# A change to a kernel

A Trainium2 kernel in raw Bass. Each change is traced through the code before it is run; then its result is given, and at the end why.

## The inputs

From the reference program:

~~~python
D_MODEL = 1024
BATCH = 1
SEQ = 256
DEPTH = 2
N_HEADS = 16
HEAD_DIM = D_MODEL // N_HEADS
N_KV_GROUPS = 4
HEADS_PER_GROUP = N_HEADS // N_KV_GROUPS
N_BRANCH = 3
CMP_LEN = 32
CMP_STRIDE = 16
CMP_HIDDEN = 4 * HEAD_DIM
SLC_LEN = 64
SLC_TOP_N = 16
WINDOW = 512
Q_BLOCK = 64
D_FF = 2816
CONV_WIDTH = 3
RMS_EPS = 1e-6
NEG_INF = -1e30
FORCE_SCORE = 1e30
GRID_W = 64
CTX_LEN = 256
N_MIXERS = 3
Q_BLOCK_2 = 128
ROPE_BASE = 10000.0
NORM_EPS = 1e-6
DIFF_DH = 64
DIFF_HEADS = D_MODEL // (2 * DIFF_DH)
GQA_DH = 128
GQA_HEADS = D_MODEL // GQA_DH
GQA_KV_HEADS = max(GQA_HEADS // 4, 1)
GQA_GROUP = GQA_HEADS // GQA_KV_HEADS
GLA_HEADS = 4
GLA_DK = D_MODEL // 2
GLA_DV = D_MODEL
GLA_DK_H = GLA_DK // GLA_HEADS
GLA_DV_H = GLA_DV // GLA_HEADS
GLA_GATE_RANK = 16
GLA_TAU = 16.0
GLA_CHUNK = 64
FFN_HIDDEN = ((8 * D_MODEL // 3 + 255) // 256) * 256
N_A = len(range(0, DEPTH, N_MIXERS))
N_B = len(range(1, DEPTH, N_MIXERS))
N_C = len(range(2, DEPTH, N_MIXERS))
def setup_inputs(seed=0):
    out = dict(first_inputs(seed))
    for name, value in second_inputs(seed + 1).items():
        if name != "x":
            out[name + "_2"] = value
    return out
def setup_inputs(seed=0):
    import zlib
    import numpy as np
    out = dict(_drawn_inputs(seed))
    spreads = {}
    factors = {'ada_b': 2.814,
     'kv_norm_g': 3.07,
     'kv_ada_b': 8.0,
     'cmp_pos': 3.199,
     'ada_b_2': 5.0,
     'norm1_g_2': 8.0,
     'norm2_g_2': 8.0,
     'diff_q_norm_2': 8.0,
     'diff_k_norm_2': 8.0,
     'diff_lambda_q1_2': 64.0,
     'diff_lambda_k1_2': 64.0,
     'diff_lambda_q2_2': 8.0,
     'diff_lambda_k2_2': 8.0,
     'diff_subln_2': 8.0,
     'gqa_q_norm_2': 8.0,
     'gqa_k_norm_2': 8.0}
    for name, (base, spread) in spreads.items():
        noise = np.random.default_rng([zlib.crc32(name.encode()), seed]).standard_normal(out[name].shape)
        drawn = base * np.exp(spread * noise) if base else spread * noise
        out[name] = jnp.asarray(drawn.astype(out[name].dtype))
    for name, factor in factors.items():
        out[name] = (out[name] * factor).astype(out[name].dtype)
    return out
~~~

## The kernel

This version passes the check below. Parts that the changes do not touch are left out, as marked.

~~~python
from contextlib import ExitStack, contextmanager
import concourse.bass as bass
import numpy as np
from concourse import mybir
F32 = mybir.dt.float32
F32R = mybir.dt.float32r
ALU = mybir.AluOpType
ACT = mybir.ActivationFunctionType
AX_X = mybir.AxisListType.X
P = 128
D = 1024
KC = D // P
SEQ = 256
FF = 2816
FC = FF // P
UNIT = 2048
WCOL = UNIT // KC
RING = 3
ADA_RING = 2
EPS = 1e-6
DH = 64
# ... lines 22 to 27 left out
MASKED = -1e30
GELU_SCALE = (2.0 / np.pi) ** 0.5
GRID_W = 64
# ... lines 31 to 36 stand in the diff
        self.marks = {}
        self.now = {}
    def done(self, ins, sem, label=None, by=1):
        ins.then_inc(sem, by)
        self.now[sem.name] = self.now.get(sem.name, 0) + by
        if label is not None:
            assert label not in self.marks, label
            self.marks[label] = self.now[sem.name]
    def at(self, label):
        return 1 if self.known is None else self.known[label]
def trace(nc, t, io, out, stop):
    ctx = ExitStack()
    with ctx:
        def sb(name, shape, dt=F32):
            return ctx.enter_context(nc.sbuf_tensor(name, shape, dt))
        def sem(name):
            return ctx.enter_context(nc.semaphore(name))
        stage = sb("stage", [P, RING, UNIT])
        w_hi = sb("w_hi", [P, RING, UNIT], F32R)
        w_lo = sb("w_lo", [P, RING, UNIT], F32R)
        ada = sb("ada", [P, ADA_RING, UNIT])
        xs = sb("xs", [P, 4, D])
        h_hi = sb("h_hi", [P, KC * 512], F32R)
        h_lo = sb("h_lo", [P, KC * 512], F32R)
# ... lines 61 to 66 left out
        cols = sb("cols", [P, 512])
        modv = sb("modv", [P, 32, 16])
        modc = sb("modc", [P, 3, 16])
        ada_row = sb("ada_row", [P, 512])
        sel = sb("sel", [P, 4])
        cond = sb("cond", [P, 2, KC, 32])
        stat = sb("stat", [P, 32])
        w2 = sb("w2", [P, 4, DH])
# ... lines 75 to 79 left out
        w_landed = [sem(f"w_landed{i}") for i in range(RING)]
        ada_landed = [sem(f"ada_landed{i}") for i in range(ADA_RING)]
        hi_done = sem("hi_done")
        lo_done = sem("lo_done")
        w_used = sem("w_used")
        ada_used = sem("ada_used")
        ada_rowed = sem("ada_rowed")
        ada_sum = sem("ada_sum")
        ada_col = sem("ada_col")
        part_done = [sem(f"part_done{i}") for i in range(3)]
        silu_done = sem("silu_done")
        mid_done = sem("mid_done")
        mhi_done = sem("mhi_done")
# ... lines 93 to 98 stand in the diff
        dve_s = sem("dve_s")
        act_s = sem("act_s")
        pool_s = sem("pool_s")
        stored = sem("stored")
        class Sub:
            pass
        col_at = {}
        pieces = []
        ncol = 0
        for name in ("ada_b", "kv_ada_b", "ada_b_2", "norm_g", "kv_norm_g", "norm1_g_2", "norm2_g_2",
                     "a_conv", "c", "c_2", "c_ctx_2", "cmp_pos", "diff_subln_2"):
            n = int(np.prod(io[name].shape)) // P
            flat = io[name]
# ... lines 112 to 121 left out
                flat = flat.rearrange("a b c (r q) -> (a b c r) q", q=P)
            col_at[name] = ncol
            pieces.append((ncol, n, flat))
# ... lines 125 to 131 stand in the diff
            if v < 11:
                return col_at["kv_ada_b"] + (v - 9) * KC
            if v < 20:
                return col_at["ada_b"] + (v - 2) * KC
            return col_at["ada_b_2"] + (v - 20) * KC
        def ada_src(v):
            if v < 9:
                return io["ada_w"][0], v
            if v < 11:
                return io["kv_ada_w"], v - 9
            if v < 20:
                return io["ada_w"][1], v - 11
            return io["ada_w_2"][(v - 20) // 6], (v - 20) % 6
# ... lines 145 to 151 stand in the diff
                     ks=[3, 4, 5, 6, 7, 0, 1, 2] if kind == "diff" else list(range(KC)), w_in=w_in, w_out=w_out, T=T, v=N["vec"], nvec=nvec, v0=v0, u=N["unit"], c=N["chunk"],
                     b=N["bstep"], sc=N["silu"], sb=list(N["step"]), g_pre=g_pre, g_post=g_post, weight=weight,
                     post=g_post is not None, units=steps * parts, bsteps=bsteps)
            N["unit"] += steps * parts + bsteps
            N["vec"] += nvec
            N["chunk"] += 2 * steps if kind in ("ffn", "conv") else 0
            N["bstep"] += bsteps
            if kind == "ffn":
                N["silu"] += 2 * steps
            for q in range(parts if kind in ("ffn", "conv") else 0):
                N["step"][q] += steps
            subs.append(s)
        subs = []
        half, one = 0.5, 1.0
        add("ffn", io["ffn_w_in"][0, 0], io["ffn_w_out"][0, 0], 256, 5, 0, norm_col(0, 0, 0), norm_col(0, 0, 1), half, 11, 2, 11)
        add("conv", io["a_w_in"][0], io["a_w_out"][0], 256, 4, 3, norm_col(0, 1, 0), norm_col(0, 1, 1), one, 4, 3, 4)
        add("ffn", io["ffn_w_in"][0, 1], io["ffn_w_out"][0, 1], 256, 5, 6, norm_col(0, 2, 0), norm_col(0, 2, 1), half, 11, 2, 11)
        add("kv", io["kv_w"], None, 256, 0, 9, col_at["kv_norm_g"], None, one, 6, 1, 0)
        add("ffn", io["ffn_w_in"][1, 0], io["ffn_w_out"][1, 0], 256, 5, 11, norm_col(1, 0, 0), norm_col(1, 0, 1), half, 11, 2, 11)
        add("nsa", io["b_w_in"][0], io["b_w_out"][0], 256, 0, 14, norm_col(1, 1, 0), norm_col(1, 1, 1), one, 5, 1, 4)
        add("ffn", io["ffn_w_in"][1, 1], io["ffn_w_out"][1, 1], 256, 5, 17, norm_col(1, 2, 0), norm_col(1, 2, 1), half, 11, 2, 11)
# ... lines 173 to 179 stand in the diff
            while prev >= 0 and (not subs[prev]["bsteps"] or tt >= subs[prev]["Td"] // P):
                prev -= 1
            return None if prev < 0 else (f"s{prev}", "x", tt, 1)
        n_units = subs[-1]["u"] + subs[-1]["units"] + subs[-1]["bsteps"]
# ... lines 184 to 187 left out
        def for_b(eng, s, f):
            if s["bsteps"] == FC // 2:
                for j in range(RING):
                    f(j, None)
                with eng.Fori(1, 3) as i:
                    for j in range(RING):
                        f(j, i)
                for j in range(3 * RING, s["bsteps"]):
                    f(j, None)
            else:
                for j in range(s["bsteps"]):
# ... lines 199 to 204 stand in the diff
        flat_gate = gate_b[:, :, :].rearrange("p c d -> p (c d)")
        flat_diag = diag[:, :, :].rearrange("p h d -> p (h d)")
        flat_ada = ada[:, :, :].rearrange("p s n -> p (s n)")
        flat_astat = astat[:, :, :, :].rearrange("p b k r -> p (b k r)")
        class Wide:
            def __init__(w, s):
                w.diff = s["kind"] == "diff"
                w.dh = 64 if w.diff else 128
                w.hh = WCOL // w.dh
                w.rope = io["rope64"] if w.diff else io["rope128"]
# ... lines 215 to 230 left out
            def nat(w, n):
                return mid[:, 8192 + n % 2 * D:8192 + n % 2 * D + w.tiles(n) * WCOL]
# ... lines 233 to 281 left out
        def h_at(buf, s, k, tt, n=1):
# ... lines 283 to 293 left out
        at = [KEEP]
# ... lines 295 to 312 left out
        qT = mid[:, 2048:4096].rearrange("p (c t) -> p c t", c=KC)
# ... lines 314 to 320 left out
        def _(sp):
            def load_unit(u, src, k, i=None, per=0, n=None):
                s = u % RING
                if u >= RING or i is not None:
                    sp.wait_ge(lo_done, u - RING + 1 + (0 if i is None else i * per))
                dst = stage[:, s, 0:k * (n or UNIT // k)].rearrange("p (k n) -> p k n", k=k)
                sp.dma_start(dst, src).then_inc(w_landed[s], 16)
            def load_vec(v, src, j, half, i=None):
# ... lines 329 to 335 stand in the diff
                    c0 = j * D if i is None else i * D + j * D
                    a = src[q * 2 * P:(q + 1) * 2 * P, bass.ds(c0, D)].rearrange("(k p) n -> p k n", p=P)
                    sp.dma_start(ada[:, s, :].rearrange("p (k n) -> p k n", k=2), a).then_inc(ada_landed[s], 16)
            def col_unit(w, c0):
                return w[:, bass.ds(c0, WCOL)].rearrange("(k p) n -> p k n", p=P)
# ... lines 341 to 343 left out
            for at, rows, flat in pieces:
                done = 0
                while done < rows:
                    k = min(rows - done, P - (at + done) % P)
                    r = (at + done) % P
                    c = (at + done) // P * P
                    sp.dma_start(diag[r:r + k, 0, c:c + P], flat[done:done + k, :]).then_inc(rows_landed, 16)
# ... lines 351 to 365 stand in the diff
            cmp_late = []
            late = []
            def single_vec(v):
                for w in late:
                    load_vec(w, *ada_src(w), 1)
                late.clear()
                if v is not None:
                    load_vec(v, *ada_src(v), 0)
                    late.append(v)
            def load_tables(s):
                w = Wide(s)
                prev = subs[s["n"] - 1]
                sp.wait_ge(pe_s, t.at((f"s{prev['n']}", "gate", prev["Td"] // 256 - 1, 1)))
                for k in range(2):
                    sp.dma_start(flat_diag[:, k * 256:k * 256 + 2 * w.dh].rearrange("p (t d) -> p t d", t=2),
                                 w.rope[k].rearrange("(t p) d -> p t d", p=P)).then_inc(tables_landed, 16)
                for k in range(2):
                    src = io[w.norms[k]][0].partition_broadcast(P).unsqueeze(1).broadcast_to([P, w.hh, w.dh])
                    sp.dma_start(flat_diag[:, 512 + k * 256:768 + k * 256].rearrange("p (h d) -> p h d", d=w.dh),
                                 src).then_inc(tables_landed, 16)
                if w.diff:
                    for k, name in enumerate(("q1", "k1", "q2", "k2")):
                        sp.dma_start(lam_in[:, k, :], io[f"diff_lambda_{name}_2"][0].partition_broadcast(P)).then_inc(lam_landed, 16)
            def b_units(s, u):
                def one_unit(j, i):
                    r0 = j * 2 * P if i is None else i * (RING * 2 * P) + j * 2 * P
                    load_unit(u + j, row_unit(s["w_out"], r0), 2, i, RING)
                    if j == 1 and i is None:
                        single_vec(None)
                for_b(sp, s, one_unit)
            for s in subs:
                u = s["u"]
                if s["kind"] == "ffn":
                    src, j0 = ada_src(s["v"]) if s["nvec"] else (None, 0)
                    def block3(k0, i):
# ... lines 401 to 420 stand in the diff
                            u += 1
                        single_vec(s["v"] + k)
                    b_units(s, u)
                elif s["kind"] in ("kv", "nsa", "diff", "gqa"):
                    if s["kind"] in ("diff", "gqa"):
                        load_tables(s)
                    for k in range(s["units"]):
                        if s["kind"] == "nsa" and k == 4:
                            load_unit(u + k, s["w_in"][:, D:D + 48].rearrange("(k p) n -> p k n", p=P), KC, n=48)
                        else:
                            load_unit(u + k, col_unit(s["w_in"], k * WCOL), KC)
                    if s["kind"] == "kv":
# ... lines 433 to 436 left out
            for tt in range(2):
                sp.wait_ge(dve_s, t.at(x_mark(len(subs), tt)))
                sp.dma_start(out[0, tt * P:(tt + 1) * P, :], xs[:, tt, :]).then_inc(stored, 16)
            sp.wait_ge(stored, 32)
# ... lines 441 to 497 left out
        def _(act):
            a = nc.scalar
            def split(n, i=None, per=0):
                if i is None and n >= n_units:
                    return
                s = n % RING
                k = 0 if i is None else i * per
                act.wait_ge(w_landed[s], 16 * (n // RING + 1) + (0 if i is None else i * (16 * per // RING)))
                if n >= RING or i is not None:
                    act.wait_ge(w_used, n - RING + 1 + k)
                a.copy(w_hi[:, s, :], stage[:, s, :]).then_inc(hi_done, 1)
            def mid_split(s, j, i=None, first=False):
                T = s["Td"]
                o = s["slots"]
                slot = j % RING
                c = 2 * j * T if i is None else i * (2 * RING * T) + 2 * j * T
                k = 0 if i is None else i * RING
# ... lines 515 to 517 left out
                elif j >= RING or i is not None:
                    act.wait_ge(w_used, u - RING + 1 + k)
# ... lines 520 to 525 left out
                elif s["kind"] not in ("ffn", "conv"):
                    act.wait_ge(act_s, t.at((f"s{s['n']}", "o")))
                elif i is None:
                    act.wait_ge(mid_done, s["c"] + (2 * j + 2 if j < RING else 2 * s["bsteps"]))
# ... lines 530 to 540 left out
                t.done(a.activation(st(0, tt, 3), st(0, tt, 1), ACT.Sqrt, scale=1.0 / D, bias=st(0, tt, 2)), act_s, (tag, "root", tt))
            def x_norm(prev, s, tt):
# ... lines 543 to 549 stand in the diff
                for h in range(2):
                    if mark is not None:
                        act.wait_ge(dve_s, t.at((mark[0], "x", tt, h)))
                    t.done(a.activation(junk(h), xs[:, tt, h * 512:(h + 1) * 512], ACT.Square, accum_out=st(1, tt, h)),
                           act_s, (tag, "xss", tt, h))
                act.wait_ge(dve_s, t.at((tag, "xmean0", tt)))
                act.wait_ge(act_s, t.at((tag, "xss", tt, 1)))
                t.done(a.activation(st(1, tt, 3), st(1, tt, 1), ACT.Sqrt, scale=1.0 / D, bias=st(1, tt, 2)), act_s, (tag, "xroot", tt))
                act.wait_ge(dve_s, t.at((tag, "rstd", tt)))
                t.done(a.activation(xn(tt)[:, 512:1024], xs[:, tt, 512:1024], ACT.Copy, scale=st(1, tt, 4)), act_s, (tag, "xnb", tt))
# ... lines 560 to 568 left out
            def first_half(prev, s):
                for tt in (2, 3):
                    x_norm(prev, s, tt)
                for k in s["ks"][0:5]:
                    hi_pair(s, k, 1)
            def boundary(prev, s):
# ... lines 575 to 579 left out
                nu = s["u"]
                if n_prev:
                    split(nu)
# ... lines 583 to 588 stand in the diff
                for tt in range(n_prev):
                    y_stats(prev, tt)
                    if tt == n_prev - 1 and s["T"] == 512:
                        act.wait_ge(w_used, nu)
                        for k in s["ks"][5:] if early_half(s) else s["ks"][0:2]:
                            hi_pair(s, k, s["cs"][0])
                    x_norm(prev, s, tt)
# ... lines 596 to 605 left out
                if n_prev:
                    split(nu + 1)
# ... lines 608 to 683 left out
            def wide_act(s, tag):
# ... lines 685 to 688 left out
                for n in range(s["units"] + 1):
                    if n < s["units"]:
                        split(u + n + AHEAD)
                        nt = w.tiles(n)
                        halves = (1, 0) if w.diff and n == 0 else range(nt // 2)
                        for half in halves:
# ... lines 695 to 700 left out
                            else:
                                c0 = (n - w.nk) * WCOL
                                dst = w.v[:, 2 * half:2 * half + 2, c0:c0 + WCOL]
                                b = b.rearrange("p (k c) -> p k c", k=2)
                            t.done(a.copy(dst, b), act_s, (tag, "ev", n, half))
                        if n < w.nk:
# ... lines 707 to 709 left out
                            t.done(a.activation(w.sq[:, 0:nt * WCOL], w.nat(n), ACT.Square), act_s, (tag, "sq", n))
# ... lines 711 to 714 left out
                    if 0 <= i < w.nk:
                        act.wait_ge(pe_s, t.at((tag, "ut", i)))
# ... lines 717 to 723 stand in the diff
                    diff_act(s, tag, w)
                else:
# ... lines 726 to 783 left out
            act.wait_ge(dve_s, t.at("cols"))
            act.wait_ge(pool_s, t.at("ones"))
# ... lines 786 to 795 stand in the diff
                    boundary(subs[si - 1] if si else None, s)
                if s["kind"] == "ffn":
                    table(ACT.Silu)
                u, c = s["u"], s["c"]
                T = s["T"]
                if s["kind"] == "ffn":
                    def step(j, i=None):
                        per = 6
                        split(u + 2 * j + 2, i, per)
# ... lines 805 to 813 left out
                        split(u + 2 * j + 3, i, per)
                    for_steps(act, s, lambda j0, i: [step(j, i) for j in range(3)])
                    step(9)
                    if T == 256:
                        mid_split(s, 0)
                    step(10)
                elif s["kind"] == "conv":
                    for j in range(4):
                        for q in range(3):
                            split(u + 3 * j + q + 2)
                    mid_split(s, 0)
                elif s["kind"] == "kv":
# ... lines 826 to 845 left out
                nxt = subs[si + 1] if si + 1 < len(subs) else None
# ... lines 847 to 850 left out
        def _(dve):
            v = nc.vector
            def split(n, i=None, per=0):
                if i is None and n >= n_units:
                    return
                s = n % RING
                dve.wait_ge(hi_done, n + 1 + (0 if i is None else i * per))
                v.tensor_tensor(w_lo[:, s, :], stage[:, s, :], w_hi[:, s, :].bitcast(F32), ALU.subtract).then_inc(lo_done, 1)
            def mid_split(s, j, i=None):
                T = s["Td"]
# ... lines 861 to 864 left out
                dve.wait_ge(mhi_done, s["b"] + j + 1 + (0 if i is None else i * RING))
                v.tensor_tensor(h_lo[:, r], mid[:, bass.ds(c, 2 * T)], h_hi[:, r].bitcast(F32), ALU.subtract).then_inc(mlo_done, 1)
            def vec_row(vi, i=None):
                dve.wait_ge(ada_used, (rv(vi) + 1) * VEC_UNITS + (0 if i is None else i * VEC_UNITS))
                v.tensor_copy(ada_row[:, :], bank[4][:, :]).then_inc(ada_rowed, 1)
            def vec_col(vi, i=None):
                dve.wait_ge(ada_sum, rv(vi) + 1 + (0 if i is None else i))
# ... lines 872 to 880 left out
                ins.then_inc(ada_col, 1)
            def mod_in(s, tag):
                dve.wait_ge(ada_col, rv(s["v0"] + 1) + 1)
                for st in range(s["T"] // 256):
                    g = cols[:, s["g_pre"]:s["g_pre"] + 8]
                    t.done(v.scalar_tensor_tensor(out=modc[:, s["A"], 8 * st:8 * st + 8], in0=modv[:, s["v0"] + 1, 8 * st:8 * st + 8],
                                                  scalar=1.0, in1=g, op0=ALU.add, op1=ALU.mult), dve_s, (tag, "A", st))
# ... lines 888 to 918 left out
            def x_norm(s, tt, meanwhile=()):
                tag = f"s{s['n']}"
                for f in meanwhile[0:1]:
                    f()
                mean(1, tt, (tag, "xss", tt, 0), (tag, "xmean0", tt))
                for f in meanwhile[1:]:
                    f()
                inverse(1, tt, (tag, "xroot", tt), (tag, "rstd", tt))
                t.done(v.tensor_scalar(xn(tt)[:, 0:512], xs[:, tt, 0:512], st(1, tt, 4), None, ALU.mult), dve_s, (tag, "xn", tt))
            def affine(s, k, tt, src_tag):
                tag = f"s{s['n']}"
                dve.wait_ge(pe_s, t.at((src_tag, "tr", tt, k // 4)))
                if s["A"]:
                    if tt:
                        dve.wait_ge(pool_s, t.at((tag, "lo", group_of(s, k, 0), 0)))
                    else:
                        dve.wait_ge(pool_s, t.at((src_tag, "lo", group_of(subs[s["n"] - 1], k, 0), 0)))
                        dve.wait_ge(pool_s, t.at((src_tag, "lo", group_of(subs[s["n"] - 1], k, 1), 1)))
                t.done(v.tensor_scalar(h32(s, k, tt), xt(s, tt, k), modc[:, s["A"], k:k + 1], modv[:, s["v0"], k:k + 1], ALU.mult, ALU.add),
                       dve_s, (tag, "h32", k, tt))
            def affine_pair(s, k, c):
# ... lines 940 to 944 left out
                t.done(v.tensor_scalar(h32_pair(k), xt_pair(c, k), modc[:, s["A"], 8 * c + k:8 * c + k + 1],
                                       modv[:, s["v0"], 8 * c + k:8 * c + k + 1], ALU.mult, ALU.add), dve_s, (tag, "h32", k, c))
            def first_half(s):
                mod_in(s, f"s{s['n']}")
                for tt in (2, 3):
                    x_norm(s, tt)
                for k in s["ks"]:
                    affine_pair(s, k, 1)
            def boundary(prev, s):
# ... lines 954 to 959 left out
                nu = s["u"]
                one = [lambda k=k, tt=tt: affine(s, k, tt, tag) for tt in range(2) for k in range(KC)]
                pair = [lambda k=k, c=c: affine_pair(s, k, c) for c in (s["cs"][1:] if early_half(s) else s["cs"]) for k in s["ks"]]
# ... lines 963 to 970 stand in the diff
                    y_update(prev, tt)
                    if s["T"] == 256:
                        x_norm(s, tt, one[0:4] if tt == 1 else ())
                    elif n_prev == 2:
                        x_norm(s, tt)
                    else:
                        x_norm(s, tt, pair[0:2] if tt == 2 else pair[2:4] if tt == 3 else ())
                if n_prev:
                    for f in one[4:] if s["T"] == 256 else pair if n_prev == 2 else pair[4:]:
                        f()
                    split(nu + 1)
            def gate(s, tag, st):
                if st == 0:
                    dve.wait_ge(ada_col, rv(s["v0"] + 2) + 1)
                gv = modv[:, s["v0"] + 2, 8 * st:8 * st + 8]
                if s["post"]:
                    t.done(v.scalar_tensor_tensor(out=modc[:, 2, 8 * st:8 * st + 8], in0=gv, scalar=s["weight"],
                                                  in1=cols[:, s["g_post"]:s["g_post"] + 8], op0=ALU.mult, op1=ALU.mult), dve_s, (tag, "G", st))
# ... lines 989 to 996 left out
            def kv_dve(s, tag):
                u = s["u"]
                for n in range(6):
                    split(u + n + AHEAD)
                    if n < 2 and s["n"] + 1 < len(subs):
                        for k in range(KC):
                            affine(subs[s["n"] + 1], k, n, tag)
# ... lines 1004 to 1011 left out
                for kv in range(2):
                    for c in range(16):
                        dve.wait_ge(dve_s, t.at((tag, "ev", kv, 1)))
                        src = kc2[:, kv, :, 2 * c:2 * c + CMP_STRIDE * (N_CMP - 1) + 1:CMP_STRIDE]
                        col = col_at["cmp_pos"] + kv * 16 + c
# ... lines 1017 to 1026 stand in the diff
                dve.wait_ge(dve_s, t.at((tag, "poly")))
                t.done(v.tensor_tensor(hx3, hx3, hx, ALU.mult), dve_s, (tag, "gin"))
                dve.wait_ge(act_s, t.at((tag, "tanh")))
                v.scalar_tensor_tensor(out=gT, in0=hx2, scalar=1.0, in1=hx, op0=ALU.add, op1=ALU.mult).then_inc(ada_col, 1)
            def nsa_dve(s, tag):
                u = s["u"]
                for n in range(5):
                    split(u + n + AHEAD)
                dve.wait_ge(pool_s, t.at(("distances", 1)))
                dve.wait_ge(act_s, t.at((tag, "gexp")))
                t.done(v.tensor_scalar(gsig[:, :, :], gsig[:, :, :], 1.0, None, ALU.add), dve_s, (tag, "g1"))
# ... lines 1038 to 1040 left out
                for J in range(len(jobs) + 1):
                    if J < len(jobs):
# ... lines 1043 to 1048 left out
                        for r in range(R):
                            slope = 2.0 ** (-8.0 * (g * R + r + 1) / HEADS)
                            sc = bank[2 * b + r % 2][:, r // 2 * 256:r // 2 * 256 + nk]
                            ins = v.scalar_tensor_tensor(out=probs[b][:, r, 0:nk], in0=d, scalar=slope, in1=sc, op0=ALU.mult, op1=ALU.add)
# ... lines 1053 to 1079 left out
            def wide_dve(s, tag):
# ... lines 1081 to 1083 left out
                dve.wait_ge(tables_landed, 64 if w.diff or subs[0]["kind"] == "gqa" else 128)
# ... lines 1085 to 1148 left out
            def diff_dve(s, tag, w):
# ... lines 1150 to 1179 left out
                t.done(v.tensor_scalar(ada_row[:, 32:64], ada_row[:, 0:32], 1.0 / P, EPS, ALU.mult, ALU.add), dve_s, (tag, "omean"))
# ... lines 1181 to 1202 left out
                        dve.wait_ge(dve_s, t.at((tag, "inv", i)))
                        t.done(v.tensor_scalar(probs_g[b], probs_g[b], astat[:, b, 3, 0:1], None, ALU.mult), dve_s, (tag, "p", i))
# ... lines 1205 to 1215 stand in the diff
                    if not early_half(s):
                        mod_in(s, tag)
                    if s["kind"] == "kv" and si + 1 < len(subs):
                        mod_in(subs[si + 1], f"s{si + 1}")
                    boundary(subs[si - 1] if si else None, s)
                u, c, T = s["u"], s["c"], s["T"]
                if s["kind"] == "ffn":
                    def step(j, i=None):
                        split(u + 2 * j + 2, i, 6)
                        split(u + 2 * j + 3, i, 6)
# ... lines 1226 to 1232 left out
                            o = (2 * j + q) * T if i is None else i * (6 * T) + (2 * j + q) * T
                            v.tensor_tensor(mid[:, bass.ds(o, T)], silu_t[:, q, 0:T], bank[2 + q][:, 0:T], ALU.mult).then_inc(mid_done, 1)
# ... lines 1235 to 1243 stand in the diff
                        if j == 10 and T == 256:
# ... lines 1245 to 1251 stand in the diff
                        gate(s, tag, 0)
                        gate(s, tag, 1)
                elif s["kind"] == "conv":
                    w0 = col_at["a_conv"]
                    for j in range(4):
                        split(u + 3 * j + 2)
                        split(u + 3 * j + 3)
                        split(u + 3 * j + 4)
                        if j == 3:
                            gate(s, tag, 0)
                        for q in range(2):
# ... lines 1263 to 1278 left out
                            w = lambda m: cols[:, w0 + m * KC + k:w0 + m * KC + k + 1]
# ... lines 1280 to 1311 left out
                nxt = subs[si + 1] if si + 1 < len(subs) else None
# ... lines 1313 to 1315 left out
        def _(pe):
            m = nc.tensor
            def vec_acc(vi, half, i=None):
                b = 0 if vi < 20 else 1
                for q in (2 * half, 2 * half + 1):
                    n = rv(vi) * VEC_UNITS + q
                    s = n % ADA_RING
                    pe.wait_ge(ada_landed[s], 16 * (n // ADA_RING + 1) + (0 if i is None else i * (16 * VEC_UNITS // ADA_RING)))
# ... lines 1324 to 1329 left out
                    ins.then_inc(ada_used, 1)
            def vec_sum(vi, i=None):
                k = 0 if i is None else i
                if vi or i is not None:
                    pe.wait_ge(ada_col, rv(vi) + k)
                pe.wait_ge(ada_rowed, rv(vi) + 1 + k)
                for c in range(4):
                    ins = m.matmul(bank[5][:, 4 * c:4 * c + 4], ada_row[:, c * P:(c + 1) * P], sel[:, :], start=True, stop=True)
                ins.then_inc(ada_sum, 1)
# ... lines 1339 to 1352 left out
            def turn(s, tt):
                tag = f"s{s['n']}"
                for h in range(2):
                    pe.wait_ge(*((act_s, t.at((tag, "xnb", tt))) if h else (dve_s, t.at((tag, "xn", tt)))))
                    for k in range(4 * h, 4 * h + 4):
                        ins = m.transpose(xt(s, tt, k), xn(tt)[:, k * P:(k + 1) * P], ident[:, :])
                    t.done(ins, pe_s, (tag, "tr", tt, h))
# ... lines 1360 to 1365 left out
            def down(s, tag, vec, after, after_s):
                T = s["Td"]
# ... lines 1368 to 1371 left out
                if vec is None:
                    pe.wait_ge(ada_col, rv(s["v"] + s["nvec"] - 1) + 1)
# ... lines 1374 to 1381 left out
                def products(j, i, tt, kcs=(0, 1), halves=((0, 1),)):
                    slot, ms = (u + j) % RING, j % RING
                    for hs in halves:
                        for kc in kcs:
                            first = i is None and j == 0 and kc == 0
# ... lines 1387 to 1397 left out
                def step(j, i):
# ... lines 1399 to 1404 left out
                if vec is not None:
# ... lines 1406 to 1410 left out
                    pe.wait_ge(ada_col, rv(vec) + 1)
# ... lines 1412 to 1435 left out
            def rows_product(s, tag, dst, slot, tt, width, first):
                T, ks = s["T"], s["ks"]
                if first and T == 512 and tt // 2 == s["cs"][0]:
                    pe.wait_ge(pool_s, t.at(lo_mark(s, ks[-1], tt // 2)))
                for k in ks:
                    if first:
# ... lines 1442 to 1448 left out
            def kv_pe(s, tag):
                u, T = s["u"], s["T"]
                for n in range(6):
                    pe.wait_ge(lo_done, u + n + 1)
                    for q in range(2):
# ... lines 1454 to 1457 left out
                        if n in (3, 5):
                            ins = rows_product(s, tag, bank[2 * (n % 2)][:, q * 256:(q + 1) * 256], (u + n) % RING, q, WCOL, False)
                            if q:
                                ins.then_inc(w_used, 1)
                        else:
                            ins = cols_product(s, bank[2 * (n % 2) + q], (u + n) % RING, q, n == 0 and q == 0)
                            if q:
                                ins.then_inc(w_used, 1)
# ... lines 1466 to 1472 stand in the diff
                    if q == 0 and s["n"] + 1 < len(subs):
                        pe.wait_ge(pool_s, t.at(lo_mark(subs[s["n"] + 1], KC - 1)))
                    for c in range(KC):
                        for hc in range(2):
                            ins = m.matmul(bank[4 + hc][:, kv * NB:(kv + 1) * NB],
                                           ada[:, n % ADA_RING, c * 256 + hc * P:c * 256 + (hc + 1) * P],
# ... lines 1479 to 1485 stand in the diff
                                 start=(hc == 0), stop=(hc == 1), tile_position=(0, 64 * half))
                for g in range(GROUPS):
                    for hc in range(2):
                        ins = m.matmul(bank[5][0:N_CMP, g * DH:(g + 1) * DH], gT[:, hc, NB + g * N_CMP:NB + (g + 1) * N_CMP],
                                       w2[:, 2 + hc, :], start=(hc == 0), stop=(hc == 1))
                t.done(ins, pe_s, (tag, "kc"))
                pe.wait_ge(act_s, t.at((tag, "kept")))
            def nsa_pe(s, tag):
                u, T = s["u"], s["T"]
                for n in range(4):
                    pe.wait_ge(lo_done, u + n + 1)
                    for q in range(2):
                        if n >= 2:
                            pe.wait_ge(act_s, t.at((tag, "ev", n - 2, q)))
                        ins = cols_product(s, bank[2 * (n % 2) + q], (u + n) % RING, q, n == 0 and q == 0)
# ... lines 1501 to 1506 left out
                for tt in range(2):
                    ins = rows_product(s, tag, bank[0][:, 48 * tt:48 * tt + 48], (u + 4) % RING, tt, 48, False)
# ... lines 1509 to 1550 left out
            def wide_pe(s, tag):
# ... lines 1552 to 1586 left out
                for J in range(len(jobs) + 3):
# ... lines 1588 to 1610 left out
                    if 0 <= J - 3:
# ... lines 1612 to 1616 left out
                        for kt in range(4 - k0):
                            fl = dict(start=(kt == 0), stop=(kt == 3 - k0))
# ... lines 1619 to 1640 left out
            for b in range((ncol + P - 1) // P):
                rows = min(P, ncol - b * P)
                ins = m.transpose(bank[0][:, b * P:b * P + rows], diag[0:rows, 0, b * P:(b + 1) * P], ident[0:rows, 0:rows])
# ... lines 1644 to 1650 stand in the diff
            def fills(s):
# ... lines 1652 to 1662 stand in the diff
                    for part in range(parts):
                        n = u + parts * j + part
                        pe.wait_ge(lo_done, n + 1 + k * parts)
                        for q in range(2):
                            if s["kind"] == "ffn":
# ... lines 1668 to 1676 left out
                            ins = cols_product(s, bank[banks[part] + q], n % RING, q, first and part == 0 and q == 0)
# ... lines 1678 to 1681 left out
                early = s["kind"] == "ffn" and T == 256
                if s["kind"] == "ffn":
# ... lines 1684 to 1708 stand in the diff
                    for j in range(4):
                        if j:
# ... lines 1711 to 1717 left out
                elif s["kind"] == "kv":
# ... lines 1719 to 1724 left out
                if s["kind"] in ("ffn", "conv") and not early:
                    for k in range(s["Td"] // 256):
                        gate(s, tag, k)
                nxt = subs[si + 1] if si + 1 < len(subs) else None
                n_tiles = s["Td"] // P
# ... lines 1730 to 1736 stand in the diff
                        vec_acc(nxt["v"], 0)
                    if not early_half(nxt):
                        turn(nxt, n_tiles - 1)
    return t
NAMES = ["x", "c", "ada_w", "ada_b", "norm_g", "ffn_w_in", "ffn_w_out", "a_w_in", "a_conv", "a_w_out", "kv_norm_g",
         "kv_ada_w", "kv_ada_b", "kv_w", "cmp_pos", "cmp_w1", "cmp_w2", "b_w_in", "b_w_out", "c_2", "ctx_2", "c_ctx_2",
         "ada_w_2", "ada_b_2", "norm1_g_2", "norm2_g_2", "ffn_w_gu_2", "ffn_w_down_2", "diff_w_in_2", "diff_w_out_2",
# ... lines 1744 to 1753 left out
def program(nc, shapes, marks):
    io = {n: nc.dram_tensor(f"in_{n}", shapes[n], F32, kind="ExternalInput").ap() for n in NAMES + ["rope64", "rope128"]}
    out = nc.dram_tensor("out_0", (1, SEQ, D), F32, kind="ExternalOutput").ap()
    return trace(nc, Tally(marks), io, out, STOP).marks
# ... lines 1758 to 1769 left out
~~~

## The check

Each version is built for the chip and then run in the instruction-level simulator with its race detector on. The run must end, and the outputs must be finite and agree with the reference within bounds. A version can fail by a data race, a semaphore race, a deadlock, NaN or inf, wrong values, a read of memory that it has not written, or a refusal by the build. The simulator fills memory that was never written with NaN and refuses most reads of bytes that still belong to an earlier tile.

## Change 1, to the kernel above

~~~diff
--- before.py
+++ after.py
@@ -31,6 +31,7 @@
 LAMBDA_INIT = 0.2
 AHEAD = 2
 VEC_UNITS = 4
+CMP_AT = 16
 class Tally:
     def __init__(self, marks=None):
         self.known = marks
@@ -93,6 +94,7 @@
         mlo_done = sem("mlo_done")
         rows_landed = sem("rows_landed")
         x_landed = sem("x_landed")
+        late_landed = sem("late_landed")
         tables_landed = sem("tables_landed")
         lam_landed = sem("lam_landed")
         pe_s = sem("pe_s")
@@ -125,7 +127,7 @@
             ncol += n
         assert ncol <= 512
         def rv(v):
-            return v if v < 17 else v + 1
+            return v if v < CMP_AT else v + 1
         def bias_col(v):
             if v < 9:
                 return col_at["ada_b"] + v * KC
@@ -145,7 +147,7 @@
         def norm_col(layer, sub, which):
             return col_at["norm_g"] + ((layer * 3 + sub) * 2 + which) * KC
         plan = [("prologue",)]
-        N = dict(unit=0, vec=3, chunk=0, bstep=0, silu=0, step=[0, 0, 0])
+        N = dict(unit=0, vec=2, chunk=0, bstep=0, silu=0, step=[0, 0, 0])
         def add(kind, w_in, w_out, T, nvec, v0, g_pre, g_post, weight, steps, parts, bsteps, Td=None):
             hb, slots = (2048, 0) if len(subs) in (4, 5, 6) else (0, 0 if (Td or T) == 512 else 2048)
             s = dict(n=len(subs), kind=kind, Td=Td or T, hb=hb, slots=slots, A=1 if len(subs) == 4 else 0, xb=0 if T == 256 and len(subs) not in (3, 4) else 4, cs=(1, 0) if kind == "diff" else (0, 1),
@@ -173,7 +175,7 @@
         add("diff", io["diff_w_in_2"][0], io["diff_w_out_2"][0], 512, 0, 20, col_at["norm1_g_2"], None, one, 12, 1, 4)
         add("ffn", io["ffn_w_gu_2"][0], io["ffn_w_down_2"][0], 512, 5, 23, col_at["norm2_g_2"], None, one, 11, 2, 11)
         add("gqa", io["gqa_w_in_2"][0], io["gqa_w_out_2"][0], 512, 0, 26, col_at["norm1_g_2"] + KC, None, one, 6, 1, 4, Td=256)
-        add("ffn", io["ffn_w_gu_2"][1], io["ffn_w_down_2"][1], 256, 0, 29, col_at["norm2_g_2"] + KC, None, one, 11, 2, 11)
+        add("ffn", io["ffn_w_gu_2"][1], io["ffn_w_down_2"][1], 256, 1, 29, col_at["norm2_g_2"] + KC, None, one, 11, 2, 11)
         subs = subs[:stop]
         def x_mark(si, tt):
             prev = si - 1
@@ -199,6 +201,8 @@
                     f(j, None)
         def y_bank(T, tt, h):
             return bank[(4 + 2 * tt + h) % 8]
+        def has_vec(s, i):
+            return s["nvec"] == 5 or s["nvec"] == 1 and i is None
         def unit_part(s, tag, n, q):
             return (w_used, s["u"] + n + 1) if q else (pe_s, t.at((tag, "pu", n)))
         nsa_jobs = [(g, tt, br, N_CMP if br == 0 else (tt + 1) * P) for g in range(GROUPS) for tt in range(2) for br in (1, 2, 0)]
@@ -329,7 +333,7 @@
                 for q in (2 * half, 2 * half + 1):
                     n = rv(v) * VEC_UNITS + q
                     s = n % ADA_RING
-                    if v == 27 and i is None:
+                    if v == subs[7]["v"] and i is None:
                         sp.wait_ge(pe_s, t.at(("ada", "free")))
                     if n >= ADA_RING or i is not None:
                         sp.wait_ge(ada_used, n - ADA_RING + 1 + (0 if i is None else i * VEC_UNITS))
@@ -351,15 +355,16 @@
                     n += 16
                     done += k
             t.marks["small_rows"] = n
-            sp.dma_start(w2[:, :, :], io["cmp_w2"].rearrange("k (h p) d -> p (k h) d", p=P)).then_inc(x_landed, 16)
             sp.dma_start(xs[:, 0:2, :], io["x"][0].rearrange("(t p) d -> p t d", p=P)).then_inc(x_landed, 16)
-            sp.dma_start(xs[:, 2:4, :], io["ctx_2"][0].rearrange("(t p) d -> p t d", p=P)).then_inc(x_landed, 16)
-            for v in range(3):
-                load_vec(v, *ada_src(v), 0)
-                load_vec(v, *ada_src(v), 1)
+            load_vec(0, *ada_src(0), 0)
+            for k in range(RING):
+                load_unit(k, subs[0]["w_in"][:, k % 2 * FF + k // 2 * WCOL:k % 2 * FF + (k // 2 + 1) * WCOL].rearrange("(k p) n -> p k n", p=P), KC)
+            load_vec(0, *ada_src(0), 1)
+            load_vec(1, *ada_src(1), 0)
+            load_vec(1, *ada_src(1), 1)
             def load_cmp(kv):
                 for q in range(2):
-                    n = 17 * VEC_UNITS + 2 * kv + q
+                    n = CMP_AT * VEC_UNITS + 2 * kv + q
                     sp.wait_ge(ada_used, n - ADA_RING + 1)
                     src = io["cmp_w1"][kv][q * D:(q + 1) * D, :].rearrange("(c p) h -> p c h", p=P)
                     sp.dma_start(ada[:, n % ADA_RING, :].rearrange("p (c h) -> p c h", c=KC), src).then_inc(ada_landed[n % ADA_RING], 16)
@@ -401,20 +406,24 @@
                         for k in range(3):
                             c0 = k * WCOL if i is None else i * (3 * WCOL) + k * WCOL
                             c1 = FF + k * WCOL if i is None else i * (3 * WCOL) + (FF + k * WCOL)
-                            load_unit(u + 2 * k, col_unit(s["w_in"], c0), KC, i, 6)
-                            load_unit(u + 2 * k + 1, col_unit(s["w_in"], c1), KC, i, 6)
+                            if i is not None or u + 2 * k >= RING:
+                                load_unit(u + 2 * k, col_unit(s["w_in"], c0), KC, i, 6)
+                            if i is not None or u + 2 * k + 1 >= RING:
+                                load_unit(u + 2 * k + 1, col_unit(s["w_in"], c1), KC, i, 6)
                             if i is None and cmp_late:
                                 load_cmp(cmp_late.pop())
-                            if k < 2 and s["nvec"]:
+                            if k < 2 and has_vec(s, i):
                                 load_vec(s["v"], src, j0, k, i)
                     for_steps(sp, s, block3)
                     for k in (9, 10):
                         load_unit(u + 2 * k, col_unit(s["w_in"], k * WCOL), KC)
                         load_unit(u + 2 * k + 1, col_unit(s["w_in"], FF + k * WCOL), KC)
-                        if s["nvec"]:
+                        if s["nvec"] == 5:
                             single_vec(s["v"] + k - 6)
                     b_units(s, u + 22)
                 elif s["kind"] == "conv":
+                    sp.dma_start(w2[:, :, :], io["cmp_w2"].rearrange("k (h p) d -> p (k h) d", p=P)).then_inc(late_landed, 16)
+                    sp.dma_start(xs[:, 2:4, :], io["ctx_2"][0].rearrange("(t p) d -> p t d", p=P)).then_inc(late_landed, 16)
                     for k in range(4):
                         for part in (1, 2, 0):
                             load_unit(u, col_unit(s["w_in"], part * D + k * WCOL), KC)
@@ -543,7 +552,10 @@
                 tag = f"s{s['n']}"
                 mark = x_mark(s["n"], tt)
                 if mark is None:
-                    act.wait_ge(x_landed, 48)
+                    if tt < 2:
+                        act.wait_ge(x_landed, 16)
+                    else:
+                        act.wait_ge(late_landed, 32)
                     if prev:
                         act.wait_ge(mid_done, prev["c"] + 2 * FC // 2)
                         act.wait_ge(w_used, prev["u"] + prev["units"])
@@ -583,6 +595,8 @@
                 else:
                     for tt in range(2):
                         x_norm(prev, s, tt)
+                    split(nu)
+                    split(nu + 1)
                     for tt in range(2):
                         for k0, n in groups(s, tt):
                             hi(s, k0, n, tt)
@@ -717,7 +731,7 @@
                         for c in range(2):
                             k = w.tiles(i) * P
                             if w.diff and i == 0 and c == 0:
-                                act.wait_ge(ada_used, (rv(26) + 1) * VEC_UNITS)
+                                act.wait_ge(ada_used, (rv(s["v"] - 1) + 1) * VEC_UNITS)
                             ins = a.copy(w.dest(i, c), bank[4 + c][:, 0:k])
                         t.done(ins, act_s, (tag, "evu", i))
                 if w.diff:
@@ -786,10 +800,7 @@
             for b, name in enumerate(("c", "c_2")):
                 a.activation(cond[:, b, :, 0], cols[:, col_at[name]:col_at[name] + KC], ACT.Silu)
             t.done(a.activation(cond[:, 1, :, 1], cols[:, col_at["c_ctx_2"]:col_at["c_ctx_2"] + KC], ACT.Silu), act_s, "cond")
-            split(0)
-            split(1)
             table(ACT.Sqrt)
-            act.wait_ge(x_landed, 48)
             for si, s in enumerate(subs):
                 tag = f"s{si}"
                 if s["A"] == 0:
@@ -963,8 +974,7 @@
                 if n_prev:
                     split(nu)
                 else:
-                    for tt in range(2):
-                        x_norm(s, tt)
+                    dve.wait_ge(dve_s, t.at((tag, "A", 0)))
                     for f in one:
                         f()
                 for tt in range(n_prev):
@@ -1017,10 +1027,10 @@
                         ins = v.tensor_scalar(blk[:, kv, c, :].rearrange("p (g n) -> p g n", g=GROUPS), src,
                                               cols[:, col:col + 1], None, ALU.add)
                     t.done(ins, dve_s, (tag, "blk", kv))
-                dve.wait_ge(ada_sum, 18)
+                dve.wait_ge(ada_sum, CMP_AT + 1)
                 v.tensor_copy(hx[:, 0, :], bank[4][:, 0:2 * NB])
                 v.tensor_copy(hx[:, 1, :], bank[5][:, 0:2 * NB]).then_inc(ada_rowed, 1)
-                dve.wait_ge(ada_rowed, 18)
+                dve.wait_ge(ada_rowed, CMP_AT + 1)
                 t.done(v.tensor_tensor(hx2, hx, hx, ALU.mult), dve_s, (tag, "sq"))
                 dve.wait_ge(dve_s, t.at((tag, "sq")))
                 t.done(v.tensor_scalar(hx3, hx2, 0.044715, 1.0, ALU.mult, ALU.add), dve_s, (tag, "poly"))
@@ -1205,11 +1215,13 @@
             for b in range((ncol + P - 1) // P):
                 dve.wait_ge(pe_s, t.at("cols_t"))
             t.done(v.tensor_copy(cols[:, 0:ncol], bank[0][:, 0:ncol]), dve_s, "cols")
-            for vi in range(3):
+            for tt in range(2):
+                x_norm(subs[0], tt)
+            split(0)
+            split(1)
+            for vi in range(2):
                 vec_row(vi)
                 vec_col(vi)
-            split(0)
-            split(1)
             for si, s in enumerate(subs):
                 tag = f"s{si}"
                 if s["A"] == 0:
@@ -1235,9 +1247,9 @@
                     def block3(j0, i):
                         for j in range(3):
                             step(j, i)
-                            if j == 1 and s["nvec"]:
+                            if j == 1 and has_vec(s, i):
                                 vec_row(s["v"], i)
-                        if s["nvec"]:
+                        if has_vec(s, i):
                             vec_col(s["v"], i)
                     for_steps(dve, s, block3)
                     for j in (9, 10):
@@ -1245,7 +1257,7 @@
                             gate(s, tag, 0)
                             mid_split(s, 0)
                         step(j)
-                        if s["nvec"]:
+                        if s["nvec"] == 5:
                             vec_row(s["v"] + j - 6)
                             vec_col(s["v"] + j - 6)
                     if T == 512:
@@ -1466,7 +1478,7 @@
                             else:
                                 t.done(ins, pe_s, (tag, "pu", n))
                 for q in range(VEC_UNITS):
-                    n = 17 * VEC_UNITS + q
+                    n = CMP_AT * VEC_UNITS + q
                     kv = q // 2
                     pe.wait_ge(ada_landed[n % ADA_RING], 16 * (n // ADA_RING + 1))
                     pe.wait_ge(dve_s, t.at((tag, "blk", kv)))
@@ -1479,7 +1491,8 @@
                                            blk[:, kv, q % 2 * KC + c, :], start=(q % 2 == 0 and c == 0), stop=(q % 2 == 1 and c == KC - 1))
                     ins.then_inc(ada_used, 1)
                 m.matmul(bank[6][0:64, 0:64], ones[:, 0:64], ones[:, 0:64], start=True, stop=True).then_inc(ada_sum, 1)
-                pe.wait_ge(ada_col, 18)
+                pe.wait_ge(ada_col, CMP_AT + 1)
+                pe.wait_ge(late_landed, 32)
                 for half in range(2):
                     for hc in range(2):
                         m.matmul(bank[6 + half][64 * half:64 * half + 64, 0:NB], w2[:, hc, :], gT[:, hc, 0:NB],
@@ -1644,7 +1657,10 @@
             t.done(ins, pe_s, "cols_t")
             pe.wait_ge(act_s, t.at("cond"))
             pe.wait_ge(pool_s, t.at(("sel", 3, 1)))
-            for vi in range(3):
+            pe.wait_ge(dve_s, t.at("cols"))
+            for tt in range(2):
+                turn(subs[0], tt)
+            for vi in range(2):
                 vec_acc(vi, 0)
                 vec_acc(vi, 1)
                 vec_sum(vi)
@@ -1652,11 +1668,6 @@
                 return s is not None and s["n"] > 0 and s["nvec"] > 0 and s["xb"] == 0
             for si, s in enumerate(subs):
                 tag = f"s{si}"
-                if si == 0:
-                    pe.wait_ge(dve_s, t.at("cols"))
-                    pe.wait_ge(ada_col, 3)
-                    for tt in range(2):
-                        turn(s, tt)
                 u, c, T = s["u"], s["c"], s["T"]
                 def up_step(j, i, parts, banks, first, also=None):
                     k = 0 if i is None else i * 3
@@ -1684,25 +1695,25 @@
                     def block3(j0, i):
                         for j in range(3):
                             first = i is None and j == 0
-                            if j < 2 and s["nvec"] and not first:
+                            if j < 2 and has_vec(s, i) and not first:
                                 vec_acc(s["v"], j, i)
                             up_step(j, i, 2, (0, 2), first,
                                     {(0, 0): (lambda: vec_acc(s["v"], 0),)} if first and s["nvec"] and not fills(s) else None)
-                        if s["nvec"]:
+                        if has_vec(s, i):
                             vec_sum(s["v"], i)
                     for_steps(pe, s, block3)
                     v9, v10 = s["v"] + 3, s["v"] + 4
                     also = {}
-                    if s["nvec"]:
+                    if s["nvec"] == 5:
                         vec_acc(v9, 0)
                     up_step(9, None, 2, (0, 2), False)
-                    if s["nvec"]:
+                    if s["nvec"] == 5:
                         vec_acc(v9, 1)
                         also[0, 1] = (lambda: vec_sum(v9), lambda: vec_acc(v10, 0))
                     if early:
                         also[1, 0] = (lambda: gate(s, tag, 0),)
                     up_step(10, None, 2, (0, 2), False, also)
-                    if s["nvec"] and not early:
+                    if s["nvec"] == 5 and not early:
                         vec_acc(v10, 1)
                         vec_sum(v10)
                 elif s["kind"] == "conv":
@@ -1730,7 +1741,7 @@
                 def after(tt):
                     if nxt and n_tiles == 4 and tt >= 2:
                         turn(nxt, tt - 2)
-                down(s, tag, s["v"] + 4 if early and s["nvec"] else None, after, nxt)
+                down(s, tag, s["v"] + 4 if early and s["nvec"] == 5 else None, after, nxt)
                 if nxt:
                     turn(nxt, n_tiles - 2)
                     if fills(nxt):
~~~

### Trace

1. The diff, in order.
- `CMP_AT = 16`; `rv` shifts at 16, not 17; new semaphore `late_landed`.
- `N["vec"]` starts at 2; the last ffn gets `nvec` 1; `has_vec` is added.
- The `("ada","free")` gate moves from v 27 to `subs[7]["v"]`.
- SP prologue: x alone on `x_landed`, vectors 0 and 1, units 0..2 early; `load_cmp` renumbered.
- SP ffn loop skips units below RING; `w2` and ctx load in conv on `late_landed`.
- ACT: waits 16 or `late_landed` 32; `split(0)`, `split(1)` move after x_norm; the diff wait becomes relative.
- DVE: x_norm and splits move ahead of two vectors; cmp counts change; vec guards.
- PE: turns move before two vectors; cmp counts; `late_landed` wait; guards on `nvec == 5`.

2. Numbering. nvec over subs 0..10 is 5,4,5,0,5,0,5,0,5,0,1. With a start of 2: ffn0 2..6, conv 7..10, ffn2 11..15, kv v=16, ffn4 16..20, nsa v=21, ffn6 21..25, diff v=26, ffn8 26..30, gqa v=31, ffn10 31. All of 0..31 occur once. Positions: rv 0..15, cmp at 16, then rv(16)=17 to rv(31)=32. The sequence is gapless.

3. Is every vector ready for its consumer? ffn0 needs 0,1 in `mod_in` (prologue) and 2 in `gate` (its own first block; wait `rv(2)+1`=3). conv 3,4,5 come from ffn0; ffn2 6,7,8 from ffn0 and conv; kv 9,10 from conv; ffn4 11..13 from ffn2; nsa 14,15 from ffn2 and 16 from ffn4; ffn6 17..19 from ffn4; diff 20..22 from ffn4 and ffn6; ffn8 23..25 from ffn6; gqa 26..28 from ffn8; ffn10 29,30 from ffn8 and 31 from itself. All precede use.

4. The loop walks three consecutive vectors from one matrix, `c0 = i * D + j * D`, with `b = 0 if vi < 20 else 1` fixed at the start. Blocks: 2-4 in `ada_w[0]`; 11-13 in `ada_w[1]` columns 0-2; 16-18 columns 5-7; 21-23 in `ada_w_2[0]` 1-3; 26-28 in `ada_w_2[1]` 0-2. None straddles a matrix or 20. Singles 19 and 20 each take their own b. `bias_col` steps KC per vector in the same matrices. Closed.

5. Compression slot: n = 64..67, same ring parity as the former 68..71. Before it `ada_sum`, `ada_rowed` and `ada_col` stand at 16; the dummy matmul brings `ada_sum` to 17, hx brings `ada_rowed` to 17, gT brings `ada_col` to 17. The waits are `CMP_AT + 1` = 17. ffn4's `vec_sum(16)` waits `ada_col` >= rv(16) = 17. The chain meets exactly.

6. Prologue deadlock? PE needs (xn,0), (xnb,0) before vec_acc(0). DVE `x_norm(subs[0])` needs ACT's xss and xroot. ACT waits `x_landed` 16, which the x DMA alone raises. ACT's x_norm does not wait for any vector. Then ACT `split(0)` needs `w_landed[0]` 16; unit 0 is issued on SP after n=0 and n=1, neither of which waits (`n >= ADA_RING` false). DVE `split(0)` waits `hi_done` 1, raised after ACT's x_norms. SP's n=2 waits `ada_used` 1, from PE, whose path needs, of SP's loads, only ones already issued. No cycle appears.

7. Units: k=0 column 0, k=1 column FF, k=2 column WCOL, the same as loop units u, u+1, u+2. The loop skips exactly those at i None for u=0; unit 3 then waits `lo_done` 1. Later subs have u >= 3, so nothing is skipped.

8. PE turn before the vectors writes the transposed x; s0 has `xb` 0, and bank 0 was read by the cols copy. `pe.wait_ge(dve_s, t.at("cols"))` now stands ahead of the turns. The vectors go to `bank[4]` and `bank[5]`. Removed `pe.wait_ge(ada_col, 3)`: the turn does not read modv, and DVE's affine needs A, covered by `mod_in` waiting rv(1)+1 = 2 and the added wait on (tag,"A",0). It also waits for the "tr" mark in `affine`. Closed.

9. Who covers ctx and w2 now? Tiles 2,3 of xs are first read by ACT in diff's x_norm, mark None, waiting `late_landed` 32, both DMAs' full total. DVE reads them after ACT's xss and xroot. w2 is read by PE after `pe.wait_ge(late_landed, 32)`. The Trainium skill's DMA page says a shared semaphore is ambiguous below the total; here only the total is awaited. A leftover wait on `x_landed` 48 would stall, but none is printed.

10. ffn10 with nvec 1: `fills` is now true (n=10, xb 0), so after gqa PE runs `vec_acc(31, 0)` into bank 4 following `turn(nxt, 0)`. gqa's y tile 0 lies in banks 4,5; the turn waits for xn 0, which DVE writes after `y_update(prev, 0)`. The bank is free. n=128,129: SP waits `ada_used` 127 and 128, reached by ffn8's last vector (n=127). Units u, u+1 ahead on SP need at most `lo_done` u-1, met inside gqa. No stall.

11. The rest of ffn10: j=0 first skips the also entry since `fills`; j=1 runs `vec_acc(31,1)`; DVE `vec_row` at j=1 waits `ada_used` 132; `vec_sum` waits `ada_col` 32 and `ada_rowed` 33; `vec_col` brings `ada_col` to 33. Loop trips with i set do nothing, on SP, DVE and PE alike. Gate waits rv(31)+1 = 33. `down` gets None and waits rv(31+1-1)+1 = 33, so banks 4,5 are drained before y overwrites them. Steps 9 and 10 are guarded on 5 on all three engines.

12. Does vector 31's load overwrite ada while gqa uses it? The load may land while gqa is still running, since the units before it only need splits. The printed user of ada there is diff: the `w.diff` guard on `ada_used`, and the untagged ("ada","free") mark. `Wide` placement is left out. By size gqa needs q 2048, k 1024 and v 1024 columns, which does not force a spill. No printed line puts gqa data in ada.

13. diff: `rv(25)+1` = 27, times 4 = 108, all earlier units used. The v == 26 gate is ffn8's first block load. Both match.

14. Forecast: the renumbering is consistent and the prologue has no cycle. The riskiest new access is the ada load for vector 31, ordered after ffn8's uses by `sp.wait_ge(ada_used, n - ADA_RING + 1 ...)`; gqa's unseen buffers are the residual risk. A pass is expected.

Verdict before the run: it passes the check (chance of passing: 77 in 100).

### Result

The version passed the check. It also gave the right result on a Trainium2 chip.

## Why change 1 passed

A near version failed with a data race:

~~~text
RaceCondition: Single-core race (core 0)
READ(modc) without proper synchronization with prior op WRITE(modc) which is DVE instruction #16, but this READ is only synchronized with DVE instructions through #15.
Prior Instruction I-4637 : DVE TensorScalarPtr wait:S[ada_col]>=2 out=[dt.float32@modc_set:[[48, 128], [1, 8]]] in=[dt.float32@modv_set+16:[[512, 128], [1, 8]], 1, dt.float32@cols_set+256:[[512, 128], [1, 8]]] op0=AluOpType.add reverse0=False op1=AluOpType.mult reverse1=False apply_transpose=False is_tensor_scalar_addr=False is_scalar_tensor_tensor=True is_tensor_tensor_scan=False negate_second_output=False  update:S[dve_s]++1
[cut]
~~~

From that version to this one:

~~~diff
--- before.py
+++ after.py
@@ -975,4 +975,5 @@
                     split(nu)
                 else:
+                    dve.wait_ge(dve_s, t.at((tag, "A", 0)))
                     for f in one:
                         f()
~~~

The tightest place is the read of `modc` at the start of sub 0. `mod_in` writes A on DVE, and `affine` reads `modc[:, s["A"], k:k + 1]` on DVE as a per-partition scalar. Before the change, `x_norm(s, tt)` for both tiles stood between them in `boundary`. Its waits likely covered A, though the bodies of `mean` and `inverse` are left out. The change moves that work into the prologue, so the two become neighbours. `affine` itself waits only for `(src_tag, "tr", ...)`, a transpose that does not depend on A, and its `pool_s` waits are skipped because sub 0 has `s["A"]` equal to 0.

The added `dve.wait_ge(dve_s, t.at((tag, "A", 0)))` orders the pair. The near version lacks just this line. Its message names the write: `wait:S[ada_col]>=2` and `modv_set+16` fit `mod_in` with v0 = 0, DVE instruction #16, while the read was synchronized only through #15. The reader is not named; it is likely the first `affine`.

The rule comes from the Trainium skill's Vector engine page: the DRAIN does not make a same-engine read-after-write safe, and a fresh per-partition scalar can be read stale. The message agrees.

The trace in hindsight. The forecast was right. Step 8 decided it: it names the wait on `(tag,"A",0)` as what covers A for `affine`, although it does not say that `x_norm` had stood between write and read. Recounts agree: the vectors run 0 to 31, `rv(31)` is 32, the compression slot is n = 64..67, and vector 31 starts at n = 128 and needs `ada_used` 132.

Step 12 rests on left-out `Wide` lines and a size estimate; the pass settles, for the simulator, that no race with gqa's buffers was found there, and the chip run gave the right result. Step 14 ranks that load as riskiest, while the near version's run shows the A read was the place that breaks.

To carry over. When a change moves work out from between a Vector-engine write and a later read of it on the same engine, check whether that work carried the only wait covering the write, above all for a per-partition scalar operand.
